# A change to a kernel

A Trainium2 kernel in raw Bass. Each change is traced through the code before it is run; then its result is given, and at the end why.

## The inputs

From the reference program:

~~~python
D_MODEL = 2048
BATCH = 1
SEQ = 128
DEPTH = 1
DEC_BATCH = 1
DEC_SEQ = 256
PAST_LEN = 128
GRID_W = 64
HEAD_DIM = 128
D_MIX = D_MODEL
D_ATTN = D_MIX // 2
D_CONV = D_MIX - D_ATTN
N_HEADS = D_ATTN // HEAD_DIM
N_KV_HEADS = 2
GQA_GROUP = N_HEADS // N_KV_HEADS
D_KV = N_KV_HEADS * HEAD_DIM
CONV_WIDTH = 3
N_EXPERTS = 16
EC_CAPACITY_FACTOR = 2
D_FF_EXPERT = D_MODEL // 2
Q_BLOCK = 128
ROPE_THETA = 10000.0
RMS_EPS = 1e-6
D_IN_PROJ = D_ATTN + 2 * D_KV + 3 * D_CONV
N_MOD = 6
kernel_name = "hybrid_attn_shortconv_ec_moe_dit_step"
_drawn_inputs = setup_inputs
def setup_inputs(seed: int = 0) -> dict:
    key = jax.random.key(seed)
    ks = jax.random.split(key, 24)
    f32 = jnp.float32
    nrm = lambda k, shape, s: jax.random.normal(k, shape, f32) * s
    d_in_s = D_MODEL ** -0.5
    return {
        "x_prompt": nrm(ks[0], (BATCH, SEQ, D_MODEL), 1.0),
        "x_sample": nrm(ks[1], (DEC_BATCH, DEC_SEQ, D_MODEL), 1.0),
        "cache_k": nrm(ks[2], (DEC_BATCH, DEPTH, PAST_LEN, N_KV_HEADS, HEAD_DIM), 1.0),
        "cache_v": nrm(ks[3], (DEC_BATCH, DEPTH, PAST_LEN, N_KV_HEADS, HEAD_DIM), 1.0),
        "c": nrm(ks[4], (DEC_BATCH, D_MODEL), 1.0),
        "c_ctx": nrm(ks[5], (D_MODEL,), 1.0),
        "w_ada": nrm(ks[6], (DEPTH, D_MODEL, N_MOD * D_MODEL), 0.5 * d_in_s),
        "b_ada": nrm(ks[7], (DEPTH, N_MOD * D_MODEL), 0.02),
        "g_norm1": 1.0 + nrm(ks[8], (DEPTH, D_MODEL), 0.02),
        "w_in": nrm(ks[9], (DEPTH, D_MODEL, D_IN_PROJ), d_in_s),
        "g_q": 1.0 + nrm(ks[10], (DEPTH, HEAD_DIM), 0.02),
        "g_k": 1.0 + nrm(ks[11], (DEPTH, HEAD_DIM), 0.02),
        "conv_w": nrm(ks[12], (DEPTH, CONV_WIDTH, D_CONV), CONV_WIDTH ** -0.5),
        "g_attn_out": 1.0 + nrm(ks[13], (DEPTH, D_ATTN), 0.02),
        "g_conv_out": 1.0 + nrm(ks[14], (DEPTH, D_CONV), 0.02),
        "w_out": nrm(ks[15], (DEPTH, D_MIX, D_MODEL), D_MIX ** -0.5),
        "g_norm2": 1.0 + nrm(ks[16], (DEPTH, D_MODEL), 0.02),
        "w_router": nrm(ks[17], (DEPTH, D_MODEL, N_EXPERTS), d_in_s),
        "w_gate": nrm(ks[18], (DEPTH, N_EXPERTS, D_MODEL, D_FF_EXPERT), d_in_s),
        "w_up": nrm(ks[19], (DEPTH, N_EXPERTS, D_MODEL, D_FF_EXPERT), d_in_s),
        "w_down": nrm(ks[20], (DEPTH, N_EXPERTS, D_FF_EXPERT, D_MODEL), D_FF_EXPERT ** -0.5),
    }
def setup_inputs(seed=0):
    import zlib
    import numpy as np
    out = dict(_drawn_inputs(seed))
    spreads = {}
    factors = {'g_norm1': 2.997, 'g_q': 8.0, 'g_attn_out': 8.0, 'g_conv_out': 8.0, 'g_norm2': 8.0}
    for name, (base, spread) in spreads.items():
        noise = np.random.default_rng([zlib.crc32(name.encode()), seed]).standard_normal(out[name].shape)
        drawn = base * np.exp(spread * noise) if base else spread * noise
        out[name] = __import__('jax').numpy.asarray(drawn.astype(out[name].dtype))
    for name, factor in factors.items():
        out[name] = (out[name] * factor).astype(out[name].dtype)
    return out
~~~

## The kernel

This version passes the check below. Parts that the changes do not touch are left out, as marked.

~~~python
from contextlib import ExitStack
import numpy as np
import concourse.bass as bass
from concourse import mybir
F32 = mybir.dt.float32
F32R = mybir.dt.float32r
ALU = mybir.AluOpType
ACT = mybir.ActivationFunctionType
AX_X = mybir.AxisListType.X
P = 128
D = 2048
KC = D // P
T_CTX, T_LAT = 128, 256
T = T_CTX + T_LAT
NT = T // P
HD = 128
NH, NKV = 8, 2
GROUP = NH // NKV
D_ATTN = NH * HD
D_CONV = D - D_ATTN
AC = D_ATTN // P
CCH = D_CONV // P
D_KV = NKV * HD
N_MOD = 6
NE = 16
FF = D // 2
FC = FF // P
CAP_CTX, CAP_LAT = 2 * T_CTX // NE, 2 * T_LAT // NE
CAP = CAP_CTX + CAP_LAT
PAIRS = NE // 2
ES = 64
PW = 2 * ES
assert CAP <= ES
# ... lines 34 to 36 left out
SLOT = 4096
BLK = 512
UC = 256
UNIT = 8 * UC
RAW = 3
PARTS = 2
BANK = 512
COLS = [(0, T_CTX), (T_CTX, T)]
EXP_AFTER = 5
H2_POOL = [k for k in range(KC) if k % 3 == 2]
H2_ACT = [k for k in range(KC) if k % 3 != 2]
EVENTS = 4 * (KC + 1)
EVENTS_FRONT = EVENTS - 5
C_ID, C_ROPE, C_IOTA = 0, P, P + 256
C_ALL = C_IOTA + ES
# ... lines 52 to 62 stand in the diff
    with ExitStack() as ctx:
        def sb(name, shape):
            return ctx.enter_context(nc.sbuf_tensor(name, shape, F32))
        def sem(name):
            return ctx.enter_context(nc.semaphore(name))
# ... lines 68 to 70 left out
        ring = sb("ring", [P, RING, SLOT])
# ... lines 72 to 78 left out
        raw = ring[:, 0:2, :].rearrange("p s n -> p (s n)")[:, 0:RAW * UNIT]
# ... lines 80 to 86 left out
        def w_part(u, part):
            o = (u % PARTS * 2 + part) * UNIT
# ... lines 89 to 95 left out
        h2_rows = x_rows
# ... lines 97 to 125 left out
        late = ring[:, 3, SLOT // 2:]
# ... lines 127 to 129 left out
        ada_buf = [ring[:, 7, 0:D], ring[:, 7, D:2 * D]]
        sq2, ssum2 = sq, ssum[0]
        rt = ring[:, 1, :]
# ... lines 133 to 139 left out
        iota = sb("iota", [P, ES])
# ... lines 141 to 145 left out
        give = early[:, 0:9 * ES].rearrange("p (t s) -> p t s", t=NT)
        pick = early[:, 9 * ES:15 * ES]
# ... lines 148 to 152 left out
        biasT = sb("biasT", [P, N_MOD * KC])
        mod3 = sb("mod", [P, N_MOD * KC, 2])
        gain = sb("gain", [P, 2, KC, 2])
        stat = sb("stat", [P, 32])
        slotP = sb("slotP", [P, 6 * PAIRS])
        affP = sb("affP", [P, 6 * PAIRS])
# ... lines 159 to 163 left out
        xs = moe_piece(KC * PW).rearrange("p (k s) -> p k s", k=KC)
        act = moe_piece(BANK)
        actT = moe_piece(BANK)
# ... lines 167 to 169 left out
        bank = [psum[:, i, :] for i in range(8)]
        small_in, cache_in, wr_in = sem("small_in"), sem("cache_in"), sem("wr_in")
        x_in = [sem(f"x_in{n}") for n in range(NT)]
        w_landed = [sem(f"w_landed{n}") for n in range(4)]
        w_used = sem("w_used")
        raw_landed = [sem(f"raw_landed{n}") for n in range(RAW)]
        hi_ready, lo_ready, unit_used = sem("hi_ready"), sem("lo_ready"), sem("unit_used")
        h_hi, h_parts_ready = sem("h_hi"), sem("h_parts_ready")
# ... lines 178 to 184 stand in the diff
        sq_ready, sq_added, sums_done = sem("sq_ready"), sem("sq_added"), sem("sums_done")
        var_ready, std_ready = sem("var_ready"), sem("std_ready")
        gains_ready, mod_rows_out, mod_turned, mod_read = sem("gains_ready"), sem("mod_rows_out"), sem("mod_turned"), sem("mod_read")
        h_dve, h_act = sem("h_dve"), sem("h_act")
        qkv_acc, qkv_out = sem("qkv_acc"), sem("qkv_out")
# ... lines 190 to 202 left out
        rows_turned, rows_out = sem("rows_turned"), sem("rows_out")
        pick_ready, gathered, xs_dve, xs_act = sem("pick_ready"), sem("gathered"), sem("xs_dve"), sem("xs_act")
# ... lines 205 to 213 left out
        gate_rows = w_gate.rearrange("a e d f -> (a e d) f")
        up_rows = w_up.rearrange("a e d f -> (a e d) f")
        down_rows = w_down.rearrange("a e f d -> (a e f) d")
# ... lines 217 to 219 left out
        U_QKV = 2 * o_b // UC
        U_CONV = 2 * 3 * D_CONV // UC
        U_OUT = 2 * D // UC
        U_ALL = U_QKV + U_CONV + U_OUT
        OUT_UNITS = [(0, 0), (1, 0), (0, 1), (1, 1)] + [(b, half) for b in range(2, U_OUT // 2) for half in range(2)]
# ... lines 225 to 234 left out
        block = ctx.enter_context(nc.Block())
        @block.sync
        def _(sp):
            for n in range(NT):
                src = x_prompt[0] if n == 0 else x_sample[0, (n - 1) * P:n * P, :]
                sp.dma_start(x_rows[:, n, :], src).then_inc(x_in[n], 16)
            sp.wait_ge(small_in, 16 * 11)
            for n in range(4):
                sp.dma_start(ring[:, n, :], ada_rows[n * P:(n + 1) * P, 0:SLOT]).then_inc(w_landed[n], 16)
            with sp.Fori(1, N_ADA1 // 4) as i:
                for n in range(4):
                    sp.wait_ge(w_used, 4 * i + (n - 3))
                    sp.dma_start(ring[:, n, :], ada_rows[bass.ds(i * 4 * P + n * P, P), 0:SLOT]).then_inc(w_landed[n], 16)
            def unit_load(u, src, half, col, more=0):
                if u >= RAW:
                    sp.wait_ge(lo_ready, more + (u - RAW + 1))
                elif u == RAW - 1:
                    sp.wait_ge(w_used, N_ADA1 - 2)
                elif u == 0:
                    sp.wait_ge(w_used, N_ADA1 - 3)
                sp.dma_start(raw_unit(u).rearrange("p (k n) -> p k n", n=UC), src[:, 8 * half:8 * half + 8, bass.ds(col, UC)])\
                    .then_inc(raw_landed[u % RAW], 16)
            for u in range(U_QKV):
                unit_load(u, in_rows, u % 2, u // 2 * UC)
            with sp.Fori(0, D_CONV // UC) as i:
                for j in range(6):
# ... lines 261 to 309 stand in the diff
                sp.dma_start(y_prompt[0, :, cols], y_rows[:, 0, cols]).then_inc(y_stored, 16)
                sp.dma_start(y_sample[0, :, cols].rearrange("(n p) d -> p n d", p=P), y_rows[:, 1:NT, cols]).then_inc(y_stored, 16)
            sp.wait_ge(y_stored, 16 * 8)
        @block.gpsimd
        def _(pool):
# ... lines 315 to 317 left out
            def ada_load(m, k, j):
                pool.wait_ge(ada_free, k + (KC * (m - 2) + 1))
                pool.dma_start(ada_buf[j], ada_rows[bass.ds(k * P, P), m * D:(m + 1) * D]).then_inc(ada_landed[j], 16)
            for m in range(2, N_MOD):
                with pool.Fori(0, KC // 2 if m < N_MOD - 1 else KC // 2 - 1) as i:
# ... lines 323 to 329 left out
            for n, k in enumerate(H2_POOL):
                nc.gpsimd.tensor_tensor(hT[:, k, :], xT[:, k, :], rstd2, ALU.mult).then_inc(h2n_pool, 1)
                pool.wait_ge(h2n_pool, n + 1)
                for c_n, (lo, hi) in enumerate(COLS):
                    last = nc.gpsimd.tensor_scalar(hT[:, k, lo:hi], hT[:, k, lo:hi], gain[:, 1, k, c_n:c_n + 1],
                                                   mod3[:, 3 * KC + k, c_n:c_n + 1], ALU.mult, ALU.add)
                last.then_inc(h2_pool, 1)
                if n == 0:
                    for j in range(2):
                        ada_load(N_MOD - 1, KC - 2 + j, j)
        @block.tensor
        def _(pe):
            def mm(out, lhsT, rhs, start, stop):
                return nc.tensor.matmul(out, lhsT, rhs, start=start, stop=stop, skip_group_check=True)
            pe.wait_ge(small_in, 16 * 11)
            nc.tensor.transpose(bank[1][:, 0:V_ALL], vec_rows, ident[0:V_ALL, 0:V_ALL])
            nc.tensor.transpose(bank[2][:, 0:N_MOD * KC], bias_rows, ident[0:N_MOD * KC, 0:N_MOD * KC]).then_inc(vec_turned, 1)
            def turn_groups(groups, src, banks, done, free):
                for g in groups:
                    free(g)
                    for j in range(4):
                        last = nc.tensor.transpose(banks[g % len(banks)][:, j * P:(j + 1) * P], src(g, j), ident[:, :])
# ... lines 352 to 359 left out
            def ada(out, k, weights, first):
                for j in range(4):
                    last = mm(out[32 * j:32 * j + 32, :], cond[:, k, :], weights[:, j * BLK:(j + 1) * BLK], first, k == KC - 1)
                return last
            def turn_mod(out, rows):
                for j in range(4):
                    last = nc.tensor.transpose(out[:, j * P:(j + 1) * P], rows[:, j * P:(j + 1) * P], ident[:, :])
                last.then_inc(mod_turned, 1)
            pe.wait_ge(cond_ready, 1)
            for k in range(N_ADA1):
                pe.wait_ge(w_landed[k % 4], 16 * (k // 4 + 1))
                for m in range(2):
                    last = ada(bank[m], k, ring[:, k % 4, m * D:(m + 1) * D], k == 0)
                last.then_inc(w_used, 1)
                if k == 4:
                    pe.wait_ge(ada_free, 2)
                    pe.wait_ge(sq_added, KC)
                    mm(bank[3][:, 0:T], ones, ssum1, True, True).then_inc(sums_done, 1)
            for m in range(2):
                pe.wait_ge(mod_rows_out, m + 1)
                turn_mod(bank[2 + m], mod_rows[m])
            def event(n):
# ... lines 382 to 388 left out
                else:
                    pe.wait_ge(mod_rows_out, m + 1)
                    turn_mod(bank[0], mod_rows[0])
            THREE = ((0, 0), (0, 1), (1, 0))
            def weights_tile(u, kk, j, part):
                return w_part(u, part)[:, kk * UC + j * P:kk * UC + (j + 1) * P]
            events = 0
            for u in range(U_QKV):
                b, half = u // 2, u % 2
                pe.wait_ge(lo_ready, u + 1)
                for kk in range(8):
                    k = 8 * half + kk
# ... lines 401 to 475 left out
            for s in range(U_CONV):
# ... lines 477 to 499 left out
                if s == 21:
                    pe.wait_ge(osq_added, 2 * NH)
                    mm(bank[3][:, 0:T], ones, ssum[0], True, True).then_inc(sums_done, 1)
# ... lines 503 to 509 left out
            for n in range(4):
                b, half = OUT_UNITS[n]
                u = U_QKV + U_CONV + n
                pe.wait_ge(lo_ready, u + 1)
                for j in range(2):
                    if n == 0:
                        pe.wait_ge(conv_out, 23 + j)
                    last = half_chunk(u, j, half, mixed, mix_wait if b == 0 and j == 0 else None, FIRST_BANKS[2 * b + j])
                    if j == 1:
                        last.then_inc(unit_used, 1)
                    elif half:
                        last.then_inc(out_acc, 1)
                    if n == 0 and j == 0:
                        pe.wait_ge(csq_added, CCH)
                        mm(bank[4][:, 0:T], ones, ssum[1], True, True).then_inc(sums_done, 1)
            def out_block(b, more):
                for half in range(2):
                    u = U_QKV + U_CONV + 2 * b + half
                    pe.wait_ge(lo_ready, 2 * more + (u + 1))
                    for j in range(2):
                        if half == 0:
                            pe.wait_ge(x1_ready, 2 * more + (2 * b + j - 1))
                        last = half_chunk(u, j, half, mixed)
                        if j == 1:
                            last.then_inc(unit_used, 1)
                        elif half:
# ... lines 536 to 540 left out
            mm(bank[3][:, 0:T], ones, ssum2, True, False)
            pe.wait_ge(sq2_ready, KC - 1)
            mm(bank[3][:, 0:T], ones, sq2[0], False, False)
            pe.wait_ge(sq2_ready, KC)
            mm(bank[3][:, 0:T], ones, sq2[1], False, True).then_inc(sums_done, 1)
            pe.wait_ge(router_ready, 1)
            mm(bank[2][:, 0:NT * NE], ones, shift_sum.rearrange("p t e -> p (t e)"), True, True)
            for k in range(KC):
                j = 32 * (k % 4)
                for n, (lo, hi) in enumerate(COLS):
                    out = bank[4 if n else 2][j:j + NE, lo + P:hi + P]
                    last = mm(out, wr_gain3[n][:, k, :], xT[:, k, lo:hi], k < 4, k >= KC - 4)
# ... lines 553 to 555 left out
            def rows_free(g):
# ... lines 557 to 560 left out
                if g >= 4:
                    pe.wait_ge(rows_out, g - 3)
            def rows_src(g, j):
                return hT[:, g // NT * 4 + j, g % NT * P:(g % NT + 1) * P]
            rows_banks = [bank[5], bank[6], bank[7], bank[1]]
# ... lines 566 to 569 left out
            turn_groups(range(3), rows_src, rows_banks, rows_turned, rows_free)
# ... lines 571 to 574 left out
            turn_groups(range(3, 6), rows_src, rows_banks, rows_turned, rows_free)
            event(EVENTS_FRONT + 2)
            turn_groups(range(6, 9), rows_src, rows_banks, rows_turned, rows_free)
            event(EVENTS_FRONT + 3)
            turn_groups(range(9, 12), rows_src, rows_banks, rows_turned, rows_free)
# ... lines 580 to 583 left out
            def gather_quarter(q):
                for kk in range(4):
                    k = 4 * q + kk
                    for t in range(NT):
                        last = mm(bank[4 + q][:, kk * PW:(kk + 1) * PW], h2_rows[:, t, k * P:(k + 1) * P],
                                  pick[:, t * PW:(t + 1) * PW], t == 0, t == NT - 1)
                last.then_inc(gathered, 1)
            def gather(i):
                pe.wait_ge(pick_ready, i + 1)
                for q in range(4):
                    gather_quarter(q)
# ... lines 595 to 617 stand in the diff
                    rows = actT[:, (f % 4) * P + (f // 4) * ES:(f % 4) * P + (f // 4 + 1) * ES]
                    for half in range(2):
                        off = (2 * f + half) * UC
                        row = ES * (half ^ e)
                        last = mm(out[row:row + ES, :], rows, ring[:, slot, off:off + UC], f == 0, f == FC - 1)
                return last
            def turn_act(i, e):
                pe.wait_ge(act_ready, 2 * i + (e + 1))
                for j in range(4):
                    last = nc.tensor.transpose(bank[4][:, j * P:(j + 1) * P], act[:, j * P:(j + 1) * P], ident[:, :])
                last.then_inc(act_turned, 1)
# ... lines 629 to 639 stand in the diff
                            pe.wait_ge(xs_dve, 2 * i + 2)
# ... lines 641 to 653 stand in the diff
                        if e == 1 and not last_pair:
                            gather(i + 1)
                            pe.wait_ge(xs_act, 2 * i + 3)
                        if not first:
                            pe.wait_ge(added, 16 * i)
# ... lines 659 to 675 stand in the diff
                            pe.wait_ge(mod_read, N_MOD)
                        if not first:
                            for k in range(KC):
                                if k >= 4:
                                    pe.wait_ge(added, 16 * i + (k - 19))
                                send_chunk(k, 4 + k % 4)
                        pe.wait_ge(give_ready, i + 1)
                        for n in range(2):
# ... lines 684 to 693 stand in the diff
                    pe.wait_ge(y_out, 2 * PAIRS - 1)
                for k, b in zip(chunks_of(q), [4, 5, 6, 7] if q == 0 else [7, 4, 5, 6]):
                    if q and b < 7:
                        pe.wait_ge(last_out, NT * (q - 1) + b - 3)
                    send_chunk(k, b, by_block=True)
            def turn_result(q):
                pe.wait_ge(added, 16 * (PAIRS - 1) + 4 * (q + 1))
                for t in range(NT):
                    for j, k in enumerate(chunks_of(q)):
                        last = nc.tensor.transpose(bank[4 + t][:, j * P:(j + 1) * P], xT[:, k, t * P:(t + 1) * P], ident[:, :])
                    last.then_inc(last_turned, 1)
            pe.wait_ge(rows_out, 12)
            pe.wait_ge(pick_ready, 1)
            round_of(0, first=True)
            with pe.Fori(1, PAIRS - 1) as i:
                round_of(i)
            round_of(PAIRS - 1, last_pair=True)
            turn_result(3)
        @block.scalar
        def _(act_e):
            a = act_e
            def copy(out, in_):
                return nc.scalar.activation(out, in_, ACT.Copy)
            a.dma_start(ident[:, :], consts[:, C_ID:C_ID + P]).then_inc(small_in, 16)
            a.dma_start(rope, consts[:, C_ROPE:C_ROPE + 256]).then_inc(small_in, 16)
            a.dma_start(iota[:, :], consts[:, C_IOTA:C_IOTA + ES]).then_inc(small_in, 16)
            for src, row, n in ((c, V_C, 16), (c_ctx.rearrange("(a d) -> a d", a=1), V_CTX, 16), (g_norm1, V_G1, 16),
                                (g_norm2, V_G2, 16), (g_attn_out, V_GA, AC), (g_conv_out, V_GC, CCH)):
                a.dma_start(vec_rows[row:row + n, :], src[0].rearrange("(k p) -> k p", p=P)).then_inc(small_in, 16)
# ... lines 723 to 728 left out
            for g in range(1, 12, 2):
                a.wait_ge(x_turned, g + 1)
                t, kk = g // 4, g % 4 * 4
                copy(xT[:, kk:kk + 4, t * P:(t + 1) * P], bank[4 + g % 4][:, :].rearrange("p (j t) -> p j t", j=4))\
# ... lines 733 to 745 left out
            def hi_part(u):
# ... lines 747 to 749 left out
                copy(w_part(u, 0), raw_unit(u)).then_inc(hi_ready, 1)
# ... lines 751 to 753 left out
            for k in range(1, KC, 2):
                for n, (lo, hi) in enumerate(COLS):
                    last = nc.scalar.activation(xhatT[:, k, lo:hi], xhatT[:, k, lo:hi], ACT.Identity,
# ... lines 757 to 759 left out
                copy(hp[:, 0, k - 1, :], xhatT[:, k - 1, :]).then_inc(h_hi, 1)
                a.wait_ge(h_act, k // 2 + 1)
                copy(hp[:, 0, k, :], xhatT[:, k, :]).then_inc(h_hi, 1)
# ... lines 763 to 769 left out
            for u in range(U_QKV):
# ... lines 771 to 774 left out
                if u % 2:
                    b = u // 2
                    for t in range(NT):
# ... lines 778 to 781 left out
                        dst = kv_rows[:, t, (b - 4) * UC:(b - 3) * UC] if b >= 4 else q_rows[:, t, b * UC:(b + 1) * UC]
                        copy(dst, bank[1 + NT * (b % 2) + t][:, 0:UC]).then_inc(qkv_out, 1)
# ... lines 784 to 788 left out
            for s in range(U_CONV + 1):
# ... lines 790 to 796 left out
                if 0 <= s - 1 < NT:
                    t = s - 1
                    a.wait_ge(qk_turned, t + 1)
                    copy(qT[:, 0:4, t * P:(t + 1) * P], bank[5][:, :].rearrange("p (h t) -> p h t", h=4))
                    copy(qT[:, 4:8, t * P:(t + 1) * P], bank[6][:, :].rearrange("p (h t) -> p h t", h=4))
                    if t == 0:
                        copy(kT[:, :, P:2 * P], bank[7][:, 2 * P:4 * P].rearrange("p (h t) -> p h t", h=2))
                    at_col = 0 if t == 0 else (1 + t) * P
                    copy(kT[:, :, at_col:at_col + P], bank[7][:, 0:2 * P].rearrange("p (h t) -> p h t", h=2))\
# ... lines 806 to 817 left out
                if 0 <= n < 2 * NH:
# ... lines 819 to 821 left out
                    if n < NH:
                        last = copy(probT[:, 0, 0:P], bank[5][:, 0:P])
                    else:
                        copy(probT[:, 0:2, :], bank[5][:, :].rearrange("p (j t) -> p j t", j=2))
                        last = copy(probT[:, 2, :], bank[6][:, 0:T_LAT])
                    last.then_inc(probT_ready, 1)
                n = s - 6
                if 0 <= n < 2 * NH:
                    lo, hi = COLS[0 if n < NH else 1]
# ... lines 831 to 833 left out
                    nc.scalar.activation(sq[0][:, lo:hi], mixT[:, n % NH, lo:hi], ACT.Square).then_inc(osq_ready, 1)
# ... lines 835 to 837 left out
                if s == 22:
                    root(ssum[0])
                    a.wait_ge(state_out, 32)
                    for k in range(AC):
                        a.wait_ge(normed, k + 1)
                        copy(ap[:, 0, k, :], mixT[:, k, :]).then_inc(mix_hi, 1)
# ... lines 844 to 846 left out
            for k in range(CCH):
# ... lines 848 to 851 left out
                copy(cp[:, 0, k, :], mixT[:, AC + k, :]).then_inc(mix_hi, 1)
# ... lines 853 to 862 left out
                for chunk in DRAINED[s]:
                    sq2_chunk(chunk)
            root(rstd2)
            a.wait_ge(gains_ready, 2)
            rows_banks = [bank[5], bank[6], bank[7], bank[1]]
# ... lines 868 to 876 stand in the diff
                    last = nc.scalar.activation(hT[:, k, lo:hi], hT[:, k, lo:hi], ACT.Identity,
                                                scale=gain[:, 1, k, n:n + 1], bias=mod3[:, 3 * KC + k, n:n + 1])
                last.then_inc(h2_act, 1)
                if m == EXP_AFTER:
                    a.wait_ge(shifted, 1)
                    nc.scalar.activation(lg, lg, ACT.Exp).then_inc(exp2_done, 1)
                if m == 7:
                    rows_copy_out(range(3))
            rows_copy_out(range(3, 12))
            def xs_copy(i):
                for q in (0, 2):
# ... lines 888 to 900 stand in the diff
                last.then_inc(y_out, 1)
            def round_of(i, first=False, last_pair=False):
                silu(i, 0, first)
                for e in range(2):
# ... lines 905 to 911 stand in the diff
            def result_out(q):
                for t in range(NT):
                    a.wait_ge(last_turned, NT * q + t + 1)
                    copy(y_rows[:, t, q * BLK:(q + 1) * BLK], bank[4 + t][:, :]).then_inc(last_out, 1)
            xs_copy(0)
            round_of(0, first=True)
            with a.Fori(1, PAIRS - 1) as i:
# ... lines 919 to 925 stand in the diff
                last.then_inc(y_last, 1)
                if q:
                    result_out(q - 1)
            result_out(3)
        @block.vector
        def _(v):
            ch = Chain(v, dve_chain)
            tt, ts, stt = nc.vector.tensor_tensor, nc.vector.tensor_scalar, nc.vector.scalar_tensor_tensor
            copy = nc.vector.tensor_copy
            v.wait_ge(vec_turned, 1)
            copy(vecT[:, :], bank[1][:, 0:V_ALL])
            copy(biasT[:, :], bank[2][:, 0:N_MOD * KC]).then_inc(vec_ready, 1)
            for g in range(0, 12, 2):
                v.wait_ge(x_turned, g + 1)
                t, kk = g // 4, g % 4 * 4
                copy(xT[:, kk:kk + 4, t * P:(t + 1) * P], bank[4 + g % 4][:, :].rearrange("p (j t) -> p j t", j=4))\
                    .then_inc(x_out_dve, 1)
            for k in range(KC):
                v.wait_ge(sq_ready, k + 1)
                if k == 0:
                    copy(ssum1, sq1[0]).then_inc(sq_added, 1)
# ... lines 947 to 956 left out
            invert_root(ssum1, bank[3][:, 0:T], D)
# ... lines 958 to 964 left out
            def mod_out(m):
                v.wait_ge(mod_turned, m + 1)
                src = bank[(2, 3, 0, 0, 0, 2)[m]][:, :].rearrange("p (c j n) -> p j c n", c=4, j=4)
                four = [P, 4, 4, 2]
                ins = tt(mod3[:, m * KC:(m + 1) * KC, :].rearrange("p (j c) n -> p j c n", j=4), src[:, :, :, 0:2],
# ... lines 970 to 972 left out
            def gains(which, scale_m, row):
                stt(gain[:, which, :, :], mod3[:, scale_m * KC:(scale_m + 1) * KC, :], 1.0,
                    vecT[:, row:row + KC].unsqueeze(2).to_broadcast([P, KC, 2]), ALU.add, ALU.mult).then_inc(gains_ready, 1)
                v.wait_ge(gains_ready, which + 1)
            v.wait_ge(w_used, N_ADA1)
            for m in range(2):
                copy(mod_rows[m], bank[m][:, :]).then_inc(mod_rows_out, 1)
# ... lines 980 to 983 left out
            def h_even(k):
                for n, (lo, hi) in enumerate(COLS):
                    last = ts(xhatT[:, k, lo:hi], xhatT[:, k, lo:hi], gain[:, 0, k, n:n + 1], mod3[:, k, n:n + 1], ALU.mult, ALU.add)
                last.then_inc(h_dve, 1)
            h_even(0)
            for k in range(0, KC, 2):
                if k + 2 < KC:
                    h_even(k + 2)
                for kk in (k, k + 1):
                    v.wait_ge(h_hi, kk + 1)
                    tt(hp[:, 1, kk, :], xhatT[:, kk, :], hp[:, 0, kk, :].bitcast(F32), ALU.subtract).then_inc(h_parts_ready, 1)
                if k == 6:
                    lo_part(1)
            def prep(b):
                src, g0 = (q_rows[:, :, b * UC:(b + 1) * UC], 0) if b < 4 else (kv_rows[:, :, 0:D_KV], HD)
                rows = src.rearrange("p t (h d) -> p t h d", d=HD)
                shape = [P, NT, 2, HD]
# ... lines 1001 to 1003 left out
                squares = tmp[:, 0:NT * UC].rearrange("p (t h d) -> p t h d", t=NT, d=HD)
                sums = stat[:, 0:2 * NT]
                ch.link(tt(squares, rows, rows, ALU.mult))
                ch.link(nc.vector.tensor_reduce(sums.rearrange("p (t h) -> p t h", t=NT), squares, AX_X, ALU.add))
                invert_root(sums, sums, HD)
                ch.link(tt(rows, rows, sums.rearrange("p (t h) -> p t h", t=NT).unsqueeze(3).to_broadcast(shape), ALU.mult))
                ch.link(tt(rows, rows, gqk[:, g0:g0 + HD].unsqueeze(1).unsqueeze(1).to_broadcast(shape), ALU.mult))
                table = rope.rearrange("p (t x) -> p t x", t=NT - 1)
                four = [P, NT - 1, 2, 32]
                for axis in range(2):
                    x1, x2 = (rows[:, 1:NT, :, 64 * axis + 32 * n:64 * axis + 32 * n + 32] for n in range(2))
# ... lines 1015 to 1026 left out
            def after_events(lo, hi):
                for n in range(lo, min(hi, EVENTS_FRONT)):
                    m, k = 2 + n // (KC + 1), n % (KC + 1)
                    if k == KC - 1:
                        v.wait_ge(ada_free, 2 + KC * (m - 1))
                        copy(mod_rows[0], bank[0][:, :]).then_inc(mod_rows_out, 1)
# ... lines 1033 to 1051 left out
            def conv_chunk(b, j):
                src = bank[1 + j][:, 0:T]
# ... lines 1054 to 1057 left out
                if b % 3 == 0:
                    copy(cu[:, j, :], src).then_inc(conv_out, 1)
                elif b % 3 == 1:
                    v.wait_ge(conv_out, 2 * b + j - 1)
                    tt(cu[:, j, :], src, cu[:, j, :], ALU.mult).then_inc(conv_out, 1)
                else:
                    m = b // 3 * 2 + j
                    tt(mixT[:, AC + m, :], src, cv, ALU.mult).then_inc(conv_out, 1)
                    if j == 0:
                        taps(m + 1)
            def csq_add(m):
                v.wait_ge(csq_ready, m + 1)
                if m == 0:
                    copy(ssum[1], sq[1]).then_inc(csq_added, 1)
# ... lines 1072 to 1078 left out
            for s in range(U_CONV + 1):
# ... lines 1080 to 1103 left out
                if 0 <= n < 2 * NH:
                    lo, hi = COLS[0 if n < NH else 1]
                    v.wait_ge(o_done, n + 1)
                    copy(mixT[:, n % NH, lo:hi], bank[7][:, 0:hi - lo]).then_inc(o_out, 1)
                    v.wait_ge(osq_ready, n + 1)
                    if n % NH == 0:
                        copy(ssum[0][:, lo:hi], sq[0][:, lo:hi]).then_inc(osq_added, 1)
                    else:
                        v.wait_ge(osq_added, n)
                        tt(ssum[0][:, lo:hi], ssum[0][:, lo:hi], sq[0][:, lo:hi], ALU.add).then_inc(osq_added, 1)
# ... lines 1114 to 1138 left out
            def x1_chunk(c):
# ... lines 1140 to 1143 left out
                src = bank[FIRST_BANKS[c] if c < 4 else 1 + c % 2]
                for n, (lo, hi) in enumerate(COLS):
                    last = stt(xT[:, c, lo:hi], src[:, lo:hi], mod3[:, 2 * KC + c, n:n + 1], xT[:, c, lo:hi],
# ... lines 1147 to 1153 left out
            def router():
# ... lines 1155 to 1162 left out
                copy(shift_sum[:, 2, :], shift_sum[:, 1, :]).then_inc(router_ready, 1)
# ... lines 1164 to 1179 left out
            invert_root(rstd2, bank[3][:, 0:T], D)
# ... lines 1181 to 1186 left out
            for n, (lo, hi) in enumerate(COLS):
                last = tt(lg_parts[:, lo:hi], bank[4 if n else 2][:, lo + P:hi + P], rstd2[:, lo:hi], ALU.mult)
# ... lines 1189 to 1202 left out
            def by_pair(ap):
                return ap[:, 0:6 * PAIRS].rearrange("p (i t e) -> p t i e", t=NT, e=2)
            ch.link(copy(by_pair(affP), lg.rearrange("p t (i e) -> p t i e", e=2)))
            v.wait_ge(aff_turned, 1)
            copy(affT, bank[3][0:NE, 0:T])
            ch.link(copy(work, bank[3][0:NE, 0:T]))
            for cap, (lo, hi) in ((CAP_CTX, COLS[0]), (CAP_LAT, COLS[1])):
                for _ in range(cap // 8):
                    ch.link(nc.vector.max(top8, work[:, lo:hi]))
                    ch.link(nc.vector.match_replace(work[:, lo:hi], top8, work[:, lo:hi], -1.0))
            ch.link(ts(mask, work, 0.0, None, ALU.is_lt))
            for first, (lo, hi) in ((0.0, COLS[0]), (float(CAP_CTX), COLS[1])):
                last = nc.vector.tensor_tensor_scan(rank[:, lo:hi], mask[:, lo:hi], affT[:, lo:hi], first, ALU.add, ALU.bypass)
# ... lines 1216 to 1219 left out
            copy(by_pair(slotP), bank[4][:, 0:NT * NE].rearrange("p (t i e) -> p t i e", t=NT, e=2)).then_inc(routed, 1)
            def make(i):
                six = [P, 6, ES]
                pick3 = pick.rearrange("p (a s) -> p a s", a=6)
                tt(pick3, slotP[:, bass.ds(6 * i, 6)].unsqueeze(2).to_broadcast(six),
                   iota[:, :].unsqueeze(1).to_broadcast(six), ALU.is_equal).then_inc(pick_ready, 1)
                v.wait_ge(pick_ready, i + 1)
                aff = affP[:, bass.ds(6 * i, 6)].rearrange("p (t e) -> p t e", e=2)
                by_tile = pick.rearrange("p (t e s) -> p t e s", t=NT, e=2)
                tt(give[:, :, 0:2 * ES].rearrange("p t (e s) -> p t e s", e=2), by_tile,
                   aff.unsqueeze(3).to_broadcast([P, NT, 2, ES]), ALU.mult)
                last = tt(give[:, :, 2 * ES:], by_tile[:, :, 0, :], aff[:, :, 0:1].to_broadcast([P, NT, ES]), ALU.mult)
                last.then_inc(give_ready, 1)
            def xs_copy(i):
                for q in (1, 3):
                    v.wait_ge(gathered, 4 * i + (q + 1))
                    copy(xs[:, 4 * q:4 * q + 4, :], bank[4 + q][:, :].rearrange("p (k s) -> p k s", k=4)).then_inc(xs_dve, 1)
            def add(k, b):
                for n, (lo, hi) in enumerate(COLS):
                    last = stt(xT[:, k, lo:hi], bank[b][:, lo:hi], mod3[:, 5 * KC + k, n:n + 1], xT[:, k, lo:hi],
                               ALU.mult, ALU.add)
                last.then_inc(added, 1)
# ... lines 1242 to 1248 stand in the diff
                        if not first:
                            for k in range(KC):
                                v.wait_ge(sent, 16 * i + (k - 15))
                                add(k, 4 + k % 4)
                        if not last_pair:
                            v.wait_ge(give_turned, 2 * i + 2)
                            make(i + 1)
                    elif not last_pair:
                        xs_copy(i + 1)
                    v.wait_ge(act_turned, 2 * i + (e + 1))
                    copy(actT, bank[4][:, :]).then_inc(actT_ready, 1)
            v.wait_ge(routed, 1)
            v.wait_ge(rows_out, 12)
            v.wait_ge(ada_free, 2 + 64)
            make(0)
            copy(act, bank[0][:, :]).then_inc(mod_rows_out, 1)
            xs_copy(0)
            mod_out(N_MOD - 1)
            round_of(0, first=True)
            with v.Fori(1, PAIRS - 1) as i:
                round_of(i)
            round_of(PAIRS - 1, last_pair=True)
            for q in range(4):
                for n, (k, b) in enumerate(zip(chunks_of(q), [4, 5, 6, 7] if q == 0 else [7, 4, 5, 6])):
                    v.wait_ge(sent, 16 * (PAIRS - 1) + 4 * q + n + 1)
                    add(k, b)
def constants():
    out = np.zeros((P, C_ALL), np.float32)
    out[:, C_ID:C_ID + P] = np.eye(P, dtype=np.float32)
    half = HD // 2
    inv = (np.float32(10000.0) ** (-np.arange(0, half, 2, dtype=np.float32) / np.float32(half))).astype(np.float32)
# ... lines 1280 to 1282 left out
    for n in range(T_LAT // P):
        rows = ang[n * P:(n + 1) * P]
        o = C_ROPE + n * P
        out[:, o:o + 64] = np.cos(rows)
        out[:, o + 64:o + 128] = np.sin(rows)
    out[:, C_IOTA:] = np.arange(ES, dtype=np.float32)
# ... lines 1289 to 1291 left out
_OUTS = [(1, T_CTX, D), (1, T_LAT, D), (1, 1, T_CTX, NKV, HD), (1, 1, T_CTX, NKV, HD)]
def kernel(**inputs):
# ... lines 1294 to 1297 left out
    for name in _INS + ["consts"]:
        a = constants() if name == "consts" else np.ascontiguousarray(inputs[name])
        arrays[f"in_{name}"] = a
        args.append(nc.dram_tensor(f"in_{name}", a.shape, mybir.dt.from_np(a.dtype), kind="ExternalInput").ap())
    for i, shape in enumerate(_OUTS):
        args.append(nc.dram_tensor(f"out_{i}", shape, F32, kind="ExternalOutput").ap())
# ... lines 1304 to 1306 left out
~~~

## The check

Each version is built for the chip and then run in the instruction-level simulator with its race detector on. The run must end, and the outputs must be finite and agree with the reference within bounds. A version can fail by a data race, a semaphore race, a deadlock, NaN or inf, wrong values, a read of memory that it has not written, or a refusal by the build. The simulator fills memory that was never written with NaN and refuses most reads of bytes that still belong to an earlier tile.

## Change 1, to the kernel above

~~~diff
--- before.py
+++ after.py
@@ -52,11 +52,14 @@
 V_C, V_CTX, V_G1, V_G2, V_GA, V_GC, V_TAP = 0, 16, 32, 48, 64, 72, 80
 V_ALL = V_TAP + 3 * CCH
 MATS = [("g", 0), ("u", 0), ("g", 1), ("d", 0), ("u", 1), ("d", 1)]
-PER_PAIR = 4 * len(MATS)
+PER_PAIR = 2 * len(MATS)
 RING = 8
+WIDE = RING // 2
+LAST = PER_PAIR * (PAIRS - 1)
 FIRST_BANKS = [1, 2, 5, 6]
 LAST_BANKS = [2, 3, 0, 1]
-ORDER = [4, 5, 6, 0, 2, 3, 7, 1]
+WIDE_AT = [4, 6, 2, 0]
+FIRST_LOADS = [4, 5, 6, 0, 2, 3, 7, 1]
 def build(nc, x_prompt, x_sample, cache_k, cache_v, c, c_ctx, w_ada, b_ada, g_norm1, w_in, g_q, g_k, conv_w,
           g_attn_out, g_conv_out, w_out, g_norm2, w_router, w_gate, w_up, w_down, consts,
           y_prompt, y_sample, state_k, state_v):
@@ -178,7 +181,7 @@
         normed, mix_hi, mix_pool = sem("normed"), sem("mix_hi"), sem("mix_pool")
         ada_landed = [sem("ada_landed0"), sem("ada_landed1")]
         ada_free = sem("ada_free")
-        moe_landed = [sem(f"moe_landed{n}") for n in range(RING)]
+        moe_landed = [sem(f"moe_landed{n}") for n in range(WIDE)]
         moe_used = sem("moe_used")
         vec_turned, vec_ready, cond_ready = sem("vec_turned"), sem("vec_ready"), sem("cond_ready")
         x_turned, x_out_dve, x_out_act = sem("x_turned"), sem("x_out_dve"), sem("x_out_act")
@@ -261,49 +264,57 @@
                     unit_load(U_QKV + j, in_rows, j % 2, i * UC + (o_u, o_c, o_b)[j // 2], 6 * i)
             for j, (b, half) in enumerate(OUT_UNITS):
                 unit_load(U_QKV + U_CONV + j, out_rows, half, b * UC)
-            def expert_load(pair, q):
-                what, e = MATS[q // 4]
-                part, slot = q % 4, ORDER[q % RING]
+            def expert_load(pair, q, sub=None):
+                what, e = MATS[q // 2]
+                part, slot = q % 2, WIDE_AT[q % WIDE]
                 if what == "d":
-                    src = down_rows[bass.ds(pair * 2 * FF + e * FF + part // 2 * BLK, BLK), :]\
-                        .rearrange("(p j) n -> p j n", j=4)[:, part % 2 * 2:part % 2 * 2 + 2, :]
-                    dst = ring[:, slot, :].rearrange("p (k n) -> p k n", k=2)
+                    src = down_rows[bass.ds(pair * 2 * FF + e * FF + part * BLK, BLK), :].rearrange("(p j) n -> p j n", j=4)
                 else:
-                    src = (gate_rows if what == "g" else up_rows)[bass.ds(pair * 2 * D + e * D + part * 512, 512), :]\
-                        .rearrange("(p k) n -> p k n", k=4)
-                    dst = ring[:, slot, :].rearrange("p (k n) -> p k n", k=4)
-                sp.dma_start(dst, src).then_inc(moe_landed[slot], 16)
-            def last_down_load(q):
-                e, part, slot = MATS[q // 4][1], q % 4, ORDER[q % RING]
+                    src = (gate_rows if what == "g" else up_rows)[bass.ds(pair * 2 * D + e * D + part * 1024, 1024), :]\
+                        .rearrange("(p k) n -> p k n", k=8)
+                rows = src.shape[1]
+                dst = ring[:, slot:slot + 2, :].rearrange("p s n -> p (s n)").rearrange("p (k n) -> p k n", k=rows)
+                lo, hi = (0, rows) if sub is None else (sub * rows // 2, (sub + 1) * rows // 2)
+                sp.dma_start(dst[:, lo:hi, :], src[:, lo:hi, :]).then_inc(moe_landed[q % WIDE], 16)
+            def last_down_load(q, sub):
+                e, part, slot = MATS[q // 2][1], q % 2 * 2 + sub, WIDE_AT[q % WIDE] + sub
                 for half in range(2):
                     first = (PAIRS - 1) * 2 * FF + e * FF + half * BLK
                     src = down_rows[first:first + BLK, part * BLK:(part + 1) * BLK].rearrange("(p j) n -> p j n", j=4)
                     dst = ring[:, slot, half * 4 * BLK:(half + 1) * 4 * BLK].rearrange("p (j n) -> p j n", j=4)
-                    sp.dma_start(dst, src).then_inc(moe_landed[slot], 16)
+                    sp.dma_start(dst, src).then_inc(moe_landed[q % WIDE], 16)
             sp.wait_ge(unit_used, U_QKV + U_CONV)
-            for q in range(RING):
-                if ORDER[q] == 7:
+            for slot in FIRST_LOADS:
+                if slot == 7:
                     sp.wait_ge(ada_free, 2 + 64)
-                if ORDER[q] == 0:
+                if slot == 0:
                     sp.wait_ge(lo_ready, U_ALL)
-                if ORDER[q] == 2:
+                if slot == 2:
                     sp.wait_ge(unit_used, U_ALL)
-                if ORDER[q] == 3:
+                if slot == 3:
                     sp.wait_ge(logits_done, 1)
-                if ORDER[q] == 1:
+                if slot == 1:
                     sp.wait_ge(routed, 1)
                     sp.wait_ge(h2_pool, len(H2_POOL))
-                expert_load(0, q)
+                expert_load(0, WIDE_AT.index(slot // 2 * 2), slot % 2)
             with sp.Fori(0, PAIRS - 1) as i:
                 for j in range(PER_PAIR):
                     sp.wait_ge(moe_used, PER_PAIR * i + (j + 1))
-                    expert_load(i + (j + RING) // PER_PAIR, (j + RING) % PER_PAIR)
-            for j in range(PER_PAIR - RING):
-                sp.wait_ge(moe_used, PER_PAIR * (PAIRS - 1) + j + 1)
-                if MATS[(j + RING) // 4][0] == "d":
-                    last_down_load(j + RING)
-                else:
-                    expert_load(PAIRS - 1, j + RING)
+                    expert_load(i + (j + WIDE) // PER_PAIR, (j + WIDE) % PER_PAIR)
+            for j, used in ((0, 1), (1, 2)):
+                sp.wait_ge(moe_used, LAST + used)
+                expert_load(PAIRS - 1, j + WIDE)
+            for j, used in ((2, 3), (3, 4)):
+                sp.wait_ge(moe_used, LAST + used)
+                for sub in range(2):
+                    last_down_load(j + WIDE, sub)
+            for j, used in ((4, 5), (5, 6)):
+                sp.wait_ge(moe_used, LAST + used)
+                expert_load(PAIRS - 1, j + WIDE)
+            for j, used in ((6, 7), (7, 9)):
+                for sub in range(2):
+                    sp.wait_ge(moe_used, LAST + used + sub)
+                    last_down_load(j + WIDE, sub)
             for q in range(4):
                 cols = slice(q * BLK, (q + 1) * BLK)
                 sp.wait_ge(last_out, NT * (q + 1))
@@ -595,23 +606,22 @@
             def send_chunk(k, b, by_block=False):
                 n, o = (k // 2 % 2, k // 4 * UC + k % 2 * P) if by_block else (k // 4 % 2, k // 8 * BLK + k % 4 * P)
                 mm(bank[b][:, 0:T], y_sb[n][:, o:o + P], giveT[n], True, True).then_inc(sent, 1)
-            def up_or_gate(slot, what, e, part):
-                for kk in range(4):
-                    k = 4 * part + kk
+            def up_or_gate(slot, what, e, part, sub):
+                for kk in range(4 * sub, 4 * sub + 4):
+                    k = 8 * part + kk
                     for half in range(2):
-                        off = kk * FF + half * BLK
+                        off = kk % 4 * FF + half * BLK
                         last = mm(bank[0 if what == "g" else 1][ES * half:ES * half + ES, :],
-                                  xs[:, k, e * ES:(e + 1) * ES], ring[:, slot, off:off + BLK], k == 0, k == KC - 1)
+                                  xs[:, k, e * ES:(e + 1) * ES], ring[:, slot + sub, off:off + BLK], k == 0, k == KC - 1)
                 return last
             def down(slot, e, part):
-                for jl in range(2):
-                    half, j = part // 2, part % 2 * 2 + jl
-                    rows = actT[:, j * P + half * ES:j * P + (half + 1) * ES]
+                for j in range(4):
+                    rows = actT[:, j * P + part * ES:j * P + (part + 1) * ES]
                     for c in range(4):
                         row = ES * (c % 2 ^ e)
-                        off = jl * D + c * BLK
-                        last = mm(bank[2 + c // 2][row:row + ES, :], rows, ring[:, slot, off:off + BLK],
-                                  part == 0 and jl == 0, part == 3 and jl == 1)
+                        off = j % 2 * D + c * BLK
+                        last = mm(bank[2 + c // 2][row:row + ES, :], rows, ring[:, slot + j // 2, off:off + BLK],
+                                  part == 0 and j == 0, part == 1 and j == 3)
                 return last
             def down_block(slot, e, part, out):
                 for f in range(FC):
@@ -629,11 +639,11 @@
                 pe.wait_ge(giveT_ready, 2 * i + 2)
                 pe.wait_ge(actT_ready, 2 * i + (e + 1))
             def landed(i, q, more=0):
-                pe.wait_ge(moe_landed[ORDER[q % RING]], 48 * i + 16 * (q // RING + 1 + more))
+                pe.wait_ge(moe_landed[q % WIDE], 48 * i + 16 * (q // WIDE + 2 + more))
             def round_of(i, first=False, last_pair=False):
                 for q in range(PER_PAIR):
-                    what, e = MATS[q // 4]
-                    part, slot = q % 4, ORDER[q % RING]
+                    what, e = MATS[q // 2]
+                    part, slot = q % 2, WIDE_AT[q % WIDE]
                     start = first and e == 0
                     if part == 0 and what == "g":
                         if e == 0 and not first:
@@ -641,13 +651,6 @@
                             pe.wait_ge(xs_act, 2 * i + 2)
                         if not start:
                             pe.wait_ge(sil_ready, 2 * i + e)
-                    if first and q < 4:
-                        for quarter in ([0, 1], [2], [3], [])[q]:
-                            gather_quarter(quarter)
-                        if q == 0:
-                            pe.wait_ge(mod_rows_out, N_MOD)
-                            turn_mod(bank[2], act)
-                        pe.wait_ge(xs_dve if q % 2 else xs_act, q // 2 + 1)
                     if part == 0 and what == "u" and not start:
                         pe.wait_ge(act_ready, 2 * i + e)
                     if part == 0 and what == "d":
@@ -659,17 +662,32 @@
                         if not start:
                             pe.wait_ge(y_out, 2 * i + e)
                         turn_act(i, e)
-                    landed(i, q, e + 1 if last_pair and what == "d" else 0)
-                    if what != "d":
-                        last = up_or_gate(slot, what, e, part)
-                    elif last_pair and e == 1:
-                        last = down_block(slot, e, part, bank[LAST_BANKS[part]][:, 0:UC])
-                    elif last_pair:
-                        last = down_block(slot, e, part, bank[2 + part // 2][:, part % 2 * UC:(part % 2 + 1) * UC])
+                    if last_pair and what == "d":
+                        for sub in range(2):
+                            block = 2 * part + sub
+                            landed(i, q, 3 * e + 1 + 2 * sub)
+                            out = bank[LAST_BANKS[block]][:, 0:UC] if e else bank[2 + block // 2][:, block % 2 * UC:(block % 2 + 1) * UC]
+                            down_block(slot + sub, e, block, out).then_inc(moe_used, 1)
+                            if e == 1:
+                                if block:
+                                    turn_result(block - 1)
+                                send_last(block)
+                        continue
+                    landed(i, q, 3 if last_pair and q >= 2 * WIDE + 2 else 0)
+                    if what == "d":
+                        last = down(slot, e, part)
                     else:
-                        last = down(slot, e, part)
+                        for sub in range(2):
+                            if first and q < 2:
+                                for quarter in ([0, 1], [2], [3], [])[2 * q + sub]:
+                                    gather_quarter(quarter)
+                                if q == 0 and sub == 0:
+                                    pe.wait_ge(mod_rows_out, N_MOD)
+                                    turn_mod(bank[2], act)
+                                pe.wait_ge(xs_dve if sub else xs_act, q + 1)
+                            last = up_or_gate(slot, what, e, part, sub)
                     last.then_inc(moe_used, 1)
-                    if q == 7:
+                    if q == 3:
                         if not first:
                             pe.wait_ge(y_out, 2 * i)
                         else:
@@ -684,10 +702,6 @@
                             for t in range(NT):
                                 last = nc.tensor.transpose(bank[2 + n][:, t * P:(t + 1) * P], give[:, t, n * ES:n * ES + P], ident[:, :])
                             last.then_inc(give_turned, 1)
-                    if last_pair and q >= PER_PAIR - 4:
-                        if part:
-                            turn_result(part - 1)
-                        send_last(part)
             def send_last(q):
                 pe.wait_ge(y_last, q + 1)
                 if q == 0:
@@ -868,9 +882,9 @@
             def rows_copy_out(groups):
                 for g in groups:
                     a.wait_ge(rows_turned, g + 1)
-                    kk = g // NT * BLK
-                    copy(h2_rows[:, g % NT, kk:kk + BLK].rearrange("p (a b) -> p a b", a=4),
-                         rows_banks[g % 4][:, :].rearrange("p (b a) -> p a b", a=4)).then_inc(rows_out, 1)
+                    part, half = g // NT // 2, g // NT % 2
+                    copy(h2_rows[:, g % NT, part * 1024:(part + 1) * 1024].rearrange("p (a b) -> p a b", a=8)[:, :, 64 * half:64 * half + 64],
+                         rows_banks[g % 4][:, :].rearrange("p (b a) -> p a b", a=8)).then_inc(rows_out, 1)
             for m, k in enumerate(H2_ACT):
                 a.wait_ge(h2n_ready, m + 1)
                 for n, (lo, hi) in enumerate(COLS):
@@ -888,13 +902,13 @@
                     a.wait_ge(gathered, 4 * i + (q + 1))
                     copy(xs[:, 4 * q:4 * q + 4, :], bank[4 + q][:, :].rearrange("p (k s) -> p k s", k=4)).then_inc(xs_act, 1)
             def silu(i, e, first):
-                a.wait_ge(moe_used, PER_PAIR * i + (4 + 8 * e))
+                a.wait_ge(moe_used, PER_PAIR * i + (2 + 4 * e))
                 if not (first and e == 0):
                     a.wait_ge(act_turned, 2 * i + e)
                 nc.scalar.activation(act.rearrange("p (a b) -> p a b", a=4), bank[0][:, :].rearrange("p (b a) -> p a b", a=4),
                                      ACT.Silu).then_inc(sil_ready, 1)
-            def rows_copy(i, e):
-                a.wait_ge(moe_used, PER_PAIR * i + (16 + 8 * e))
+            def rows_copy(i, e, last_pair=False):
+                a.wait_ge(moe_used, PER_PAIR * i + (10 if last_pair else 8 + 4 * e))
                 for half in range(2):
                     row = ES * (half ^ e)
                     last = copy(y_sb[half][row:row + ES, :].rearrange("p (b n) -> p b n", b=2), psum[row:row + ES, 2:4, :])
@@ -905,7 +919,7 @@
                     a.wait_ge(give_turned, 2 * i + (e + 1))
                     copy(giveT[e], bank[2 + e][:, 0:T]).then_inc(giveT_ready, 1)
                 silu(i, 1, first)
-                rows_copy(i, 0)
+                rows_copy(i, 0, last_pair)
                 if not last_pair:
                     xs_copy(i + 1)
                     rows_copy(i, 1)
@@ -919,7 +933,7 @@
                 round_of(i)
             round_of(PAIRS - 1, last_pair=True)
             for q in range(4):
-                a.wait_ge(moe_used, PER_PAIR * PAIRS - 3 + q)
+                a.wait_ge(moe_used, LAST + 13 + q)
                 for half in range(2):
                     row = ES * (half ^ 1)
                     last = copy(y_sb[half][row:row + ES, q * UC:(q + 1) * UC], bank[LAST_BANKS[q]][row:row + ES, 0:UC])
@@ -1242,7 +1256,7 @@
             def round_of(i, first=False, last_pair=False):
                 for e in range(2):
                     v.wait_ge(sil_ready, 2 * i + (e + 1))
-                    v.wait_ge(moe_used, PER_PAIR * i + (8 if e == 0 else 20))
+                    v.wait_ge(moe_used, PER_PAIR * i + (4 if e == 0 else 12 if last_pair else 10))
                     by_row = act.rearrange("p (a b) -> p a b", a=4)
                     tt(by_row, bank[1][:, :].rearrange("p (b a) -> p a b", a=4), by_row, ALU.mult).then_inc(act_ready, 1)
                     if e == 0:
~~~

### Trace

1. The hunks in diff order.
   - Constants: `PER_PAIR` 24 to 12, plus `WIDE`=4, `LAST`=84, `WIDE_AT`=[4,6,2,0] and `FIRST_LOADS`.
   - `moe_landed`: 8 semaphores to 4.
   - SP queue: expert loads fill two ring slots at once, the first pair's are split in halves, and the last pair's order is unrolled.
   - PE: `up_or_gate`, `down` and `landed` are re-indexed. In `round_of`, the gathers move after `landed`, the last down blocks sit in a `sub` loop, and the `q == 7` hook becomes `q == 3`.
   - ACT: `rows_copy_out` gets a new column permutation of `h2_rows`, and the `moe_used` thresholds change in `silu`, `rows_copy` and the final loop.
   - DVE: `moe_used` thresholds change in `round_of`.

2. Shapes of the loads. A gate part is 1024 rows as `(p k) n`, k=8, so a partition gets 8×1024 = 8192 elements, which is two slots of 4096. A down part is 512 rows as `(p j) n`, j=4, so 4×2048 = 8192. The half `lo:hi` is 4×1024 or 2×2048 = 4096, exactly one slot. `WIDE_AT.index(slot // 2 * 2)` maps 4,5→0; 6,7→1; 2,3→2; 0,1→3. `FIRST_LOADS` is 4,5,6,0,2,3,7,1, each slot once, with its old wait. No slot is unloaded.

3. Does the weight row match the xs row? In a gate part, partition p and index kk hold row `part*1024 + 8p + kk`. `rows_copy_out` for G = g//3 gives part=G//2, half=G%2. The source column c = 8b+a of chunk group G is feature 1024·part + 512·half + 8b + a. It is written to column part·1024 + a·128 + 64·half + b. With p = 64·half+b and kk = a, the feature is part·1024 + 8p + kk. For G=1, c=9: feature 521; b=1, a=1, p=65, and 8·65+1 = 521. It closes. `gather_quarter` reads columns k·128 onward after `pe.wait_ge(rows_out, 12)`. Group 0 now touches columns up to 1024 instead of 512. Lines that could put another live tile in those columns are left out, so nothing is claimed there.

4. PE indices. `up_or_gate` with part=1, sub=1: kk=4..7, k=12..15, offset kk%4·1024 in `slot + 1`. It is the tail of the 8-row run. `down`: j=0,1 in `slot`, j=2,3 in `slot + 1`, offset j%2·2048. Start is at part 0, j 0, and stop at part 1, j 3. Each (bank, row) group sees 8 matmuls, as before.

5. The first pair: is xs read before it is copied? (q,sub) = (0,0) gathers quarters 0 and 1 and waits `xs_act` 1 (quarter 0). (0,1) gathers quarter 2 and waits `xs_dve` 1 (quarter 1). (1,0) gathers quarter 3 and waits `xs_act` 2. (1,1) waits `xs_dve` 2. Chunks 8q+4·sub match. `landed(0,1)` now precedes the gather of quarter 3, and needs slot 7, whose load needs `ada_free` 66. `make(0)` on DVE also follows `v.wait_ge(ada_free, 2 + 64)`, and PE waits `pick_ready` 1 before the round. So that count has arrived already, and no cycle arises.

6. `moe_used` in ordinary pairs counts g0=2, u0=4, g1=6, d0=8, u1=10, d1=12. `silu` waits 2 and 6, DVE waits 4 and 10, `rows_copy` waits 8 and 12. All agree. The SP loop waits 12i+j+1 before loading q=j+4, the same `q % WIDE`, so the previous reader has finished.

7. `moe_used` in the last pair counts q0–q5 = 1..6, q6 = 7,8, q7 = 9,10, q8,q9 = 11,12, q10 = 13,14, q11 = 15,16. `rows_copy` waits 10, DVE waits 12, the final ACT loop waits `LAST + 13 + q`. SP: q4,q5 after 1,2; q6,q7 after 3,4; q8,q9 after 5,6; q10 halves after 7,8; q11 halves after 9,10. Every reuse waits for the right reader.

8. `moe_landed` totals in ordinary pairs. The first two halves give 32, and `landed(0,0)` waits 16·2 = 32, the full total. Then q=4 waits 48, q=8 waits 64, and pair 1 q=0 waits 48+32 = 80. One load per semaphore is outstanding after the start, since the reload follows `moe_used`. Pair 7 starts at 336+32 = 368.

9. `moe_landed[2]` in the last pair. q=6 is issued by
   `for sub in range(2): last_down_load(j + WIDE, sub)` with no wait between the two subs. Each sub issues two DMAs, all four doing `.then_inc(moe_landed[q % WIDE], 16)`. The total runs 368 → 400 → 432.
   PE waits `landed(i, q, 3 * e + 1 + 2 * sub)`: for sub 0 that is 336+16·(1+2+1) = 400, and for sub 1 it is 432. The numbers are right if the DMAs finish in issue order. Must they? The Trainium skill's DMA page states that completion is not FIFO per issuing engine, and that with two DMAs in flight on one semaphore a wait for the first's count can be filled by the second's increments.

10. Following it: 400 means 32 increments out of 64 possible. A mixture of sub 0's and sub 1's increments can supply the 32 while slot 2 still receives its half blocks. PE then runs `down_block(slot + 0, ...)` over slot 2. No other wait stands between: `turn_act` orders only act and actT. In the old code each slot had its own semaphore, and both its DMAs were awaited together (`e + 1` added 16 for the second DMA), so no partial count was ever relied on.

11. The same holds for `moe_landed[3]` with q=7. For q=10, sub 0 waits 336+16·8 = 464 from 432, and sub 1 waits 496. SP waits `LAST + 7` and then `LAST + 8` between the halves. The second wait is on PE's use of the older block, not on the first half's landing, so both halves can be in flight. q=11 with 9 and 10 is alike. The 464 wait can be met by different increments too.

12. The first-pair halves share a semaphore as well, but their wait is for the full 32, so order does not matter there. The local name `block` in `round_of` shadows the outer one only inside that function, and the engine decorators keep theirs.

13. Weighing: layouts, counts, slot reuse and deadlock order close. What remains is the partial wait on a semaphore shared by four concurrent DMAs in the last pair, certain in structure on every schedule. The unordered read of slot 2 behind it is also a data race, but its cause is the wait that different increments can meet. The forecast is a semaphore race, first at `landed(7, 6, 1)`.

Verdict before the run: it fails with a semaphore race (chance of passing: 10 in 100).

### Result

The version failed with a semaphore race.

~~~text
SemaphoreRace: PE (I-4902) waits for semaphore $127 moe_landed2 >= 400, which can be met by SP (I-358) (incremented it to 384), SP (I-359) (incremented it to 400) and also by SP (I-360) (incremented it to 416), SP (I-361) (incremented it to 432): on hardware the wait may pass after either.
~~~

## Trying a fix

Step 9 found it: PE I-4902 is q=6, sub 0, at 400; SP I-358 and I-359 load slot 2, I-360 and I-361 slot 3. One wait for the full 432 counts all four. The same hoisted line cures q=7, q=10 and q=11.

~~~diff
--- before.py
+++ after.py
@@ -664,7 +664,7 @@
                         turn_act(i, e)
                     if last_pair and what == "d":
+                        landed(i, q, 3 * e + 3)
                         for sub in range(2):
                             block = 2 * part + sub
-                            landed(i, q, 3 * e + 1 + 2 * sub)
                             out = bank[LAST_BANKS[block]][:, 0:UC] if e else bank[2 + block // 2][:, block % 2 * UC:(block % 2 + 1) * UC]
                             down_block(slot + sub, e, block, out).then_inc(moe_used, 1)
~~~

The waits become 432 for q=6 and q=7 and 496 for q=10 and q=11, each the full total, so no partial set of increments can meet them. The next loads on those semaphores follow `moe_used` counts raised after the wait. Waiting for sub 1 brings no cycle: its latest requirement is `LAST + 10`, raised before q=10. What remains is the permuted `h2_rows` columns, whose neighbours rest on left-out lines. Chance of passing: 85 in 100.

The patched version passed the check.

The pass confirms that waiting for each full total, 432 and then 496, removes the fault; the patched version was not run on a chip. The patch cures it but adds more order than needed: `down_block` at sub 0 now also waits for the slot of sub 1, so that overlap is given up. Another place to mend was `last_down_load`, with one semaphore per block. The hoisted line for q=7, q=10 and q=11 was not tested alone.

## Why change 1 failed

The rule is that a wait for part of the increments in flight on one semaphore does not say which DMA has landed. It comes from the Trainium skill's DMA page: completion is not FIFO per issuing engine. Before the change each slot had its own semaphore, and the wait for each down block of the last pair covered both of its DMAs.

A chip would likely be harmed: `down_block` could multiply stale weights. That page reports stale reads from a shared semaphore on trn2. This kernel was not run on a chip.

The trace in hindsight. Steps 9 and 10 decided it. One side figure is false. Step 3 says "Group 0 now touches columns up to 1024"; with a up to 7, half 0 and b up to 63, the last column is 7·128+63 = 959. Nothing rested on it. Step 1's "the first pair's are split in halves" holds only for that pair's first four loads; the `Fori` loop loads the rest whole. Step 10's "`turn_act` orders only act and actT" overlooks its `pe.wait_ge(giveT_ready, 2 * i + 2)`; that wait concerns no weight load, so the conclusion stands. Step 3 also left open what else lives in those `h2_rows` columns; the patched version keeps that permutation and passes, which settles it for the simulator. Step 11's loads, q=7, q=10 and q=11, were not reported by the run; in the patched version they still share their semaphores, but each wait there is for the full total.

To carry over. When a change merges per-slot DMA semaphores, check each wait for less than the full total in flight: if two loads on one semaphore can be outstanding together, a partial count does not say which has landed.
